# One gated block with convolution, chunked RWKV recurrence and feed-forward layers

A Trainium2 kernel in Tile, and a series of changes to it. Each change is traced through the code, then its result is given.

`wload` brings weights in by DMA in blocks of 128 columns and splits each into an F32R high and low part, and `wmul` sums three products per 128-row slice in a PSUM bank of tag `mm`. Four groups of two blocks go through `group_k`, `group_prep`, `group_solve`, `group_solve2`, `group_chain` and `group_post`, with the state carried from chunk to chunk in tiles of tag `S`. The strings in `WINDOWS` slot other work between these steps: `c` builds a convolution input and stores it in `z_d`, `t` applies the 31 taps and stores the result in `conv_d`, and `g` computes a gate. The convolution's mean and variance are taken in the last group; after the groups it is projected, and output and feed-forward matmuls follow. Pools with fixed slot counts per tag hold the tiles, and semaphores derived from tracked reads and writes order the engines, while `forward` and `issue_after` steer only the schedule.

## The inputs

The reference program's inputs, by name, type and shape:

~~~text
x: float32 [1, 512, 1024]
c: float32 [1, 1024]
w_ada: float32 [1, 1024, 6144]
b_ada: float32 [1, 6144]
g_norm1: float32 [1, 1024]
w_in: float32 [1, 1024, 7424]
conv_w: float32 [1, 31, 1024]
conv_b: float32 [1, 1024]
conv_ln_g: float32 [1, 1024]
conv_ln_b: float32 [1, 1024]
w_conv_pw: float32 [1, 1024, 1024]
b_conv_pw: float32 [1, 1024]
rwkv_mix: float32 [1, 3328]
rwkv_w0: float32 [1, 1024]
rwkv_w2: float32 [1, 64, 1024]
rwkv_a0: float32 [1, 1024]
rwkv_a2: float32 [1, 64, 1024]
rwkv_g2: float32 [1, 128, 1024]
rwkv_k_k: float32 [1, 1024]
rwkv_k_a: float32 [1, 1024]
rwkv_r_k: float32 [1, 16, 64]
rwkv_gn_g: float32 [1, 1024]
rwkv_gn_b: float32 [1, 1024]
w_rwkv_o: float32 [1, 1024, 1024]
w_out: float32 [1, 1024, 1024]
g_norm2: float32 [1, 1024]
w_ff1: float32 [1, 1024, 4096]
w_ff2: float32 [1, 4096, 1024]
g_final: float32 [1024]
~~~

## The kernel

This version passes the check below. Parts that the changes do not touch are left out, as marked.

~~~python
from contextlib import ExitStack, contextmanager
import concourse.bass as bass
import concourse.tile as tile
from concourse import mybir
from concourse._compat import with_exitstack
F32 = mybir.dt.float32
F32R = mybir.dt.float32r
AF = mybir.ActivationFunctionType
ALU = mybir.AluOpType
AX = mybir.AxisListType
PSUM = bass.MemoryType.PSUM
P = 128
T = 512
D = 1024
KC = 8
C = 64
NCH = 8
TAPS = 31
TQ, TG = 4, 8
WINDOWS = ("tctcgg|g", "tctcgg|tg", "tcgc|tggg", "tggg|ggg")
FORWARD = {
    "k": (10, 10, 10, 10), "solve": (127, 153, 48, -153), "window": (0, 7, -47, -43), "chain": (-98, 348, 51, 37),
    "post": (64, 3, 0, 359), "between": (49, 49, 49, 49), "norm": (300,), "silu": (-100,), "amid": (500,),
}
PREP_AT = (0, 6)
SOLVE_AT = (1, 13, 13, 13)
NORM_AT, NORM_STEP = 63, 9
POST_AT = 5
EARLY = 2
PAD = TAPS
ZW = PAD + T
ZS = T + TQ * (TG - 1)
KAPPA = 0.6065306597126334
VEC = {}
_n = 0
for _name, _w in (
    ("c", 8), ("b_ada", 48), ("g_norm1", 8), ("conv_b", 8), ("ln_g", 8), ("ln_b", 8), ("b_pw", 8),
    ("mix", 26), ("w0", 8), ("a0", 8), ("k_k", 8), ("k_a", 8), ("r_k", 8), ("gn_g", 8), ("gn_b", 8),
    ("g_norm2", 8), ("g_final", 8), ("conv_w", 8 * TQ * TG),
):
    VEC[_name] = (_n, _w)
    _n += _w
NVEC = _n
CST = {}
# ... lines 45 to 48 left out
NCST = _n
@with_exitstack
def tile_block(ctx: ExitStack, tc: tile.TileContext, xT, vec, cst, x0, w_ada, w_in, w2a2, g2w,
               w_pw, w_o, w_out, w_ff1, w_ff2, out):
    nc = tc.nc
    sb = ctx.enter_context(tc.tile_pool(name="sb", bufs=1))
    pools = {}
    ps = ctx.enter_context(tc.tile_pool(name="ps", bufs=1, space=PSUM))
    dve, act, pool, pe = nc.vector, nc.scalar, nc.gpsimd, nc.tensor
    cnt = [0]
    def nm(s):
        cnt[0] += 1
        return f"{s}{cnt[0]}"
    @contextmanager
    def forward(section, g=0, shift=True):
        off = FORWARD[section][g]
        if not off:
            yield
            return
        with tc.high_priority(offset=off):
            a = tc.cur_priority
            yield
            n = tc.cur_priority - a
        if shift:
            tc.cur_priority += n
    A2 = {"BK", "Pt", "s4", "X", "tm", "TT", "kk", "co", "w2t"}
    def t2k(shape=(P, T), dt=F32, tag="t2k", bufs=9):
        home = sb if tag == "t2k" else pools["A2" if tag in A2 else "A"]
        return home.tile(list(shape), dt, name=nm(tag), tag=tag, bufs=bufs)
    def b8(dt=F32, shape=(P, 4, T)):
        return sb.tile(list(shape), dt, name=nm("b8"), tag="b8", bufs=4)
    def g8(dt=F32, shape=(P, 4, T)):
        return pools["B"].tile(list(shape), dt, name=nm("g8"), tag="g8", bufs=8)
    def psum(tag, bufs, shape=(P, T), name=None):
        return ps.tile(list(shape), F32, name=nm(name or tag), tag=tag, bufs=bufs)
    def pmisc(shape=(P, T), name="misc"):
        return psum("misc", 2, shape, name)
    vt = sb.tile([P, NVEC], F32, name="vt")
    ct = sb.tile([P, NCST - P], F32, name="ct")
    def V(name, j=0, w=1):
        o = VEC[name][0] + j
        return vt[:, o:o + w]
    def K(name):
        o, w = CST[name]
        return ct[:, o:o + w]
    ident, gmask, blk32, stk = (K(n) for n in ("ident", "gmask", "blk32", "stk"))
    ones = sb.tile([P, P], F32, name="ones")
    pool.memset(ones, 1.0)
    cmask = sb.tile([P, T], F32, name="cmask")
# ... lines 98 to 100 left out
    cols = sb.tile([P, 136], F32, name="cols")
# ... lines 102 to 110 left out
    def ada_sum(m, half, pieces, alloc, home):
        c0 = m * D + half * 512
        acc = home.tile([P, 512], F32, name=nm("asum"), tag="asum", bufs=2)
        kc, first = 0, True
        for n in pieces:
            wa = alloc(n)
            nc.sync.dma_start(wa, w_ada[kc * P:(kc + n) * P, c0:c0 + 512].rearrange("(k p) c -> p k c", p=P))
            for i in range(n):
                if first:
                    dve.tensor_scalar(acc, wa[:, i, :], csil[:, kc:kc + 1], None, ALU.mult)
                    first = False
                else:
                    dve.scalar_tensor_tensor(acc, wa[:, i, :], csil[:, kc:kc + 1], acc, ALU.mult, ALU.add)
                kc += 1
        return acc
    def ada_col(m, half, acc):
        pc, b = pmisc((P, 4)), m * 8 + half * 4
        for j in range(4):
            pe.matmul(pc[:, j:j + 1], acc[:, j * P:(j + 1) * P], ones[:, 0:1], start=True, stop=True)
        dve.tensor_tensor(ada[:, b:b + 4], pc, V("b_ada", b, 4), ALU.add)
    def rms_sum(src, ssum, kc):
        if kc == 0:
            act.activation(ssum, src, AF.Square)
        else:
            sq = sb.tile([P, T], F32, name=nm("nsq"), tag="nsq", bufs=2)
            act.activation(sq, src, AF.Square)
            dve.tensor_tensor(ssum, ssum, sq, ALU.add)
    def bcast_rows(dst, rows):
        for q in range(4):
            pe.matmul(dst[:, q * P:(q + 1) * P], e4[:, q, :], rows, start=True, stop=True)
    def rms_rows(pq, sq, start, stop):
        for q in range(4):
            pe.matmul(pq[32 * q:32 * q + 32, :], ones[:, 0:32], sq[:, q * P:(q + 1) * P], start=start, stop=stop,
                      tile_position=(0, 32 * q))
    def rms_finish(ssum, ei):
        pq = pmisc((P, P))
        rms_rows(pq, ssum, True, True)
        return rms_tail(pq, ei)
    def rms_tail(pq, ei):
        rt = sb.tile([P, P], F32, name=nm("nrm"), tag="nrm", bufs=1)
        act.activation(rt, pq, AF.Sqrt, scale=1.0 / D, bias=eps[:, ei:ei + 1])
        dve.reciprocal(rt, rt)
        pr = pmisc((P, T), "rmsb")
        bcast_rows(pr, rt)
        return pr
    def pair(al=None):
        t = [(al or b8)(F32R) for _ in range(2)]
        return lambda kc: t[kc // 4][:, kc % 4, :]
    last, last_low, dense_log = [None], [None], []
    def wload(src, r0, c0, own=None):
        raw = sb.tile([P, KC, P], F32, name=nm("raw"), tag="raw", bufs=2)
        nc.sync.dma_start(raw, src[r0:r0 + D, c0:c0 + P].rearrange("(k p) c -> p k c", p=P))
        wH, wL = ((own or sb).tile([P, KC, P], F32R, name=nm(n), tag="e" + n if own else n, bufs=2) for n in ("wH", "wL"))
        act.copy(wH, raw)
        last_low[0] = pool.tensor_tensor(wL, raw, wH, ALU.subtract)
        return wH, wL, raw
    def wmul(w, aH, aL):
        wH, wL, raw = w
        acc, steps = psum("mm", 3), []
        for kc in range(KC):
            steps.append(pe.matmul(acc, wH[:, kc, :], aH(kc), start=kc == 0, stop=False))
            steps.append(pe.matmul(acc, wH[:, kc, :], aL(kc), start=False, stop=False))
            steps.append(pe.matmul(acc, wL[:, kc, :], aH(kc), start=False, stop=kc == KC - 1))
        last[0] = steps[-1]
        dense_log.append(steps)
        return acc
    def dense(src, r0, c0, aH, aL):
        return wmul(wload(src, r0, c0), aH, aL)
    def after_dense():
        return tc.issue_after(last[0].ins)
    @contextmanager
    def amid(n, d=-1):
        with forward("amid", shift=False), tc.issue_after(dense_log[d][n].ins):
            yield
    def shift_mul(raw, col, eng):
        with tc.issue_after(last_low[0].ins):
            eng.tensor_tensor(raw, raw, col.unsqueeze(2).to_broadcast([P, KC, P]), ALU.mult)
        return raw
    def chunk_sum(raw):
        red = t2k((P, P))
        dve.reduce_sum(red, raw.rearrange("p k c -> p c k"), AX.X)
        return red
    def shift_col(dst, raw, col, eng):
        red = chunk_sum(shift_mul(raw, col, eng))
        with after_dense():
            pe.matmul(dst, red, ones[:, 0:1], start=True, stop=True)
    def w_in_block(c0):
        return dense(w_in, 0, c0, hH, hL)
    def shifted(acc, dst, j):
        act.activation(dst, acc, AF.Copy, scale=mix1[:, j:j + 1])
        dve.scalar_tensor_tensor(dst[:, 1:T], acc[:, 0:T - 1], V("mix", j), dst[:, 1:T], ALU.mult, ALU.add)
    stM = ExitStack()
    mid = stM.enter_context(tc.tile_pool(name="mid", bufs=1))
    st0 = ExitStack()
    start = st0.enter_context(tc.tile_pool(name="start", bufs=1))
    order = ExitStack()
    order.enter_context(tc.manual_schedule())
    xt = [start.tile([P, 4, T], F32, name=nm("xb"), tag="xb", bufs=2) for i in range(2)]
# ... lines 209 to 215 left out
    def wa_load(m, half, pieces, homes=()):
        c0, kc, r = m * D + half * 512, 0, []
        for n in pieces:
            wa = homes[kc // 4][:, kc % 4:kc % 4 + n] if homes else start.tile([P, n, 512], F32, name=nm("wa"), tag="wa", bufs=5)
            nc.sync.dma_start(wa, w_ada[kc * P:(kc + n) * P, c0:c0 + 512].rearrange("(k p) c -> p k c", p=P))
            r += [wa[:, i, :] for i in range(n)]
            kc += n
        return r
    def wa_sum(acc, rows, kcs, first=False):
        for kc in kcs:
            if first:
                dve.tensor_scalar(acc, rows[kc], csil[:, kc:kc + 1], None, ALU.mult)
                first = False
            else:
                dve.scalar_tensor_tensor(acc, rows[kc], csil[:, kc:kc + 1], acc, ALU.mult, ALU.add)
    def wa_acc():
        return start.tile([P, 512], F32, name=nm("asum"), tag="asum", bufs=2)
    def wa_cols(pc, w, col):
        for j in range(4):
            pe.matmul(pc[:, j:j + 1], w[:, j * P:(j + 1) * P], col, start=True, stop=True)
    def warm(n):
        t = psum("ch", 2)
        for i in range(n):
            pe.matmul(t[:, 0:P], ones, cmask[:, 0:P], start=True, stop=True)
    gal = lambda dt: start.tile([P, 4, T], dt, name=nm("g8"), tag="g8", bufs=4)
    gH, gL = pair(gal), pair(gal)
    early = [D, 0, D + P, P]
    ew = [tuple((sb if n < 2 and i < 2 else start).tile([P, KC, P], dt, name=nm("ew"), tag=tag if n < 2 and i < 2 else "e" + tag,
# ... lines 244 to 246 left out
    eacc_p = [psum("mm", 3) for i in range(3)] + [psum("Y", 1)]
    def early_load(half):
        for (wH, wL, raw), c0 in zip(ew, early):
            nc.sync.dma_start(raw[:, half * 4:half * 4 + 4], w_in[half * 512:half * 512 + 512, c0:c0 + P].rearrange("(k p) c -> p k c", p=P))
    def early_high(i, half):
        k = slice(half * 4, half * 4 + 4)
        act.copy(ew[i][0][:, k], ew[i][2][:, k])
    def early_low(i, half, eng):
        wH, wL, raw = ew[i]
        k = slice(half * 4, half * 4 + 4)
        eng.tensor_tensor(wL[:, k], raw[:, k], wH[:, k], ALU.subtract)
    def early_mul(i, kcs):
        (wH, wL, raw), acc = ew[i], eacc_p[i]
        for kc in kcs:
            pe.matmul(acc, wH[:, kc, :], gH(kc), start=kc == 0, stop=False)
            pe.matmul(acc, wL[:, kc, :], gH(kc), start=False, stop=False)
            last[0] = pe.matmul(acc, wH[:, kc, :], gL(kc), start=False, stop=kc == KC - 1)
    def early_rows(kc):
        for i in range(4):
            early_mul(i, (kc,))
    def scale(half, pcs):
        b, o = slice(8 + half * 4, 12 + half * 4), slice(half * 4, half * 4 + 4)
        for i, pc in enumerate(pcs):
            dve.tensor_tensor(ada[:, b], pc, ada[:, b] if i else V("b_ada", 8 + half * 4, 4), ALU.add)
        dve.scalar_tensor_tensor(G1[:, o], ada[:, b], 1.0, V("g_norm1", half * 4, 4), ALU.add, ALU.mult)
    def scaled_high(kc):
        act.activation(gH(kc), x0f(kc), AF.Copy, scale=G1[:, kc:kc + 1])
    def scaled_low(kc):
        dve.scalar_tensor_tensor(gL(kc), x0f(kc), G1[:, kc:kc + 1], gH(kc), ALU.mult, ALU.subtract)
    def normed(kc):
        pool.tensor_tensor(x0f(kc), x0f(kc), rs, ALU.mult)
    pq = pmisc((P, P))
    for kc in range(KC):
        sq = sb.tile([P, T], F32, name=nm("nsq"), tag="nsq", bufs=2)
# ... lines 281 to 331 left out
    for kc in range(6):
        act.activation(w00[kc], w00[kc], AF.Copy, scale=csil[:, kc:kc + 1])
        if kc:
            pool.tensor_tensor(s00, s00 if kc > 1 else w00[0], w00[kc], ALU.add)
    dve.tensor_scalar(mix1, V("mix", 0, 26), -1.0, 1.0, ALU.mult, ALU.add)
    dve.tensor_scalar(ka1, V("k_a", 0, 8), -1.0, 1.0, ALU.mult, ALU.add)
    wa_sum(s01, w01, range(KC), True)
    wa_sum(s00, w00, (6, 7))
    eacc, zs = [], {}
    nc.sync.dma_start(ct[:, 512:], cst[:, 512:NCST - P])
    blk = start.tile([P, P], F32, name="blk")
    nc.sync.dma_start(blk, cst[:, NCST - P:])
    R0 = 2 * D
    pc = pmisc((P, 8))
    for i in range(4):
# ... lines 347 to 350 left out
        if i % 2:
            zs[i // 2] = mid.tile([P, ZW], F32, name=nm("z"), tag="z", bufs=2)
            pool.memset(zs[i // 2][:, 0:PAD], 0.0)
            ea = zs[i // 2][:, PAD:]
        else:
            ea = t2k()
        eacc.append(ea)
        if i < 3:
            act.copy(ea, eacc_p[i])
        if i < 2:
            lw = [] if i == 0 else lw
            lw.append(wload(w_in, 0, R0 + 3 * D + i * P, own=start if i else None))
    dve.tensor_tensor(ada[:, 0:8], pc, V("b_ada", 0, 8), ALU.add)
    hH, hL = pair(), pair()
    lacc = [psum("mm", 3) for i in range(2)]
    rows = []
    def h_row(kc):
        t = t2k()
        if kc % 2:
            act.activation(t, x0f(kc), AF.Identity, scale=G1[:, kc:kc + 1], bias=ada[:, kc:kc + 1])
        else:
            dve.tensor_scalar(t, x0f(kc), G1[:, kc:kc + 1], ada[:, kc:kc + 1], ALU.mult, ALU.add)
        rows.append(t)
    def low_rank_mul(i, kc):
        acc, (wH, wL, raw) = lacc[i], lw[i]
        pe.matmul(acc, wH[:, kc, :], hH(kc), start=kc == 0, stop=False)
        pe.matmul(acc, wL[:, kc, :], hH(kc), start=False, stop=False)
        last[0] = pe.matmul(acc, wH[:, kc, :], hL(kc), start=False, stop=kc == KC - 1)
    h_row(0)
    h_row(1)
    for kc in range(KC):
        act.copy(hH(kc), rows[kc])
        if kc + 2 < KC:
            h_row(kc + 2)
        dve.tensor_tensor(hL(kc), rows[kc], hH(kc), ALU.subtract)
        low_rank_mul(0, kc)
        if kc < 5:
            low_rank_mul(1, kc)
        if kc == 2:
            act.copy(eacc[3], eacc_p[3])
    for kc in range(5, KC):
        low_rank_mul(1, kc)
    order.close()
    blkr = mid.tile([P, P], F32R, name="blkr")
    act.copy(blkr, blk)
    csum = mid.tile([P, T], F32, name="csum")
    dram = ctx.enter_context(tc.tile_pool(name="dram", bufs=1, space=bass.MemoryType.DRAM))
    conv_d = [dram.tile([P, T], F32, name=f"conv{j}", tag=f"conv{j}") for j in range(KC)]
    z_d = [dram.tile([P, ZW], F32, name=f"z{j}", tag=f"z{j}") for j in range(KC)]
    def conv_out(p, z):
        nc.sync.dma_start(z_d[p], z)
    xwa = t2k()
    sgx = mid.tile([P, T], F32, name="sgx")
    shifted(lacc[0], xwa, 24)
    act.activation(xwa[0:64, :], xwa[0:64, :], AF.Tanh)
    XW, XA = (mid.tile([P, T], F32R, name=n) for n in ("XW", "XA"))
    low = t2k()
    act.copy(XW[0:64], xwa[0:64])
    act.copy(XA[64:128], xwa[64:128])
    dve.tensor_tensor(low[0:64], xwa[0:64], XW[0:64], ALU.subtract)
    dve.tensor_tensor(low[64:128], xwa[64:128], XA[64:128], ALU.subtract)
    act.copy(XW[64:128], low[0:64])
    act.copy(XA[0:64], low[64:128])
    shifted(lacc[1], sgx, 25)
# ... lines 415 to 420 left out
    for p in range(2):
        act.activation(eacc[2 * p], eacc[2 * p], AF.Sigmoid, bias=ecol[:, 2 * p:2 * p + 1])
        za = eacc[2 * p + 1]
        dve.scalar_tensor_tensor(za, za, ecol[:, 2 * p + 1:2 * p + 2], eacc[2 * p], ALU.add, ALU.mult)
        conv_out(p, zs[p])
    st0.close()
    def conv_in(p):
        acc_b = w_in_block(D + p * P)
        sz = t2k(tag="cv", bufs=2)
        act.activation(sz, acc_b, AF.Sigmoid)
        z = mid.tile([P, ZW], F32, name=nm("z"), tag="z", bufs=2)
        pool.memset(z[:, 0:PAD], 0.0)
        acc_a = w_in_block(p * P)
        dve.tensor_tensor(z[:, PAD:], acc_a, sz, ALU.mult)
        return z
    def conv_rows(p):
        zr = pools["A2"].tile([P, 4, ZS], F32, name=nm("zr"), tag="zr", bufs=1)
        src = z_d[p].rearrange("(q c) x -> c q x", c=32)
        for j in range(TQ):
            nc.sync.dma_start(zr[32 * j:32 * j + 32], src[:, :, j:j + ZS])
        wd = sb.tile([P, 4, TG, 32], F32, name=nm("raw"), tag="raw", bufs=2)
        w = V("conv_w", p * TQ * TG, TQ * TG).rearrange("p (q g) -> p q g", g=TG)
        for q in range(4):
            dve.tensor_tensor(wd[:, q], stk.unsqueeze(1).to_broadcast([P, TG, 32]), w[:, q].unsqueeze(2).to_broadcast([P, TG, 32]), ALU.mult)
        return zr, wd
    def conv_taps(p):
        zr, wd = conv_rows(p)
        acc, steps = psum("mm", 3), []
        for g in range(TG):
            for q in range(4):
                steps.append(pe.matmul(acc[32 * q:32 * q + 32], wd[:, q, g], zr[:, q, TQ * g:TQ * g + T], start=g == 0, stop=g == TG - 1,
                                       tile_position=(0, 32 * q)))
        last[0] = steps[-1]
        o = csum if p == 0 else sb.tile([P, T], F32, name=nm("nsq"), tag="nsq", bufs=2)
        act.activation(o, acc, AF.Identity, bias=V("conv_b", p))
        nc.sync.dma_start(conv_d[p], o)
        if p:
            pool.tensor_tensor(csum, csum, o, ALU.add)
    NB = 2
    yo_d = [dram.tile([P, T], F32, name=f"yo{j}", tag=f"yo{j}") for j in range(KC)]
    vb_d = [dram.tile([P, T], F32, name=f"vb{j}", tag=f"vb{j}") for j in range(KC)]
    def r3(ap):
        return ap.rearrange("p (c t) -> p c t", t=C)
    def atile(tag, shape, bufs=1):
        return pools["A2" if tag in A2 else "A"].tile(list(shape), F32, name=nm(tag), tag=tag, bufs=bufs)
    class Grp:
        pass
    def group_k(g):
        G = Grp()
        blocks = [g * NB + b for b in range(NB)]
        G.k, G.a, G.sg, G.vb = [], [], [], []
        pss = pmisc((P, NB, P), "ss")
        def low_rank(p):
            w2t = pools["A2"].tile([P, 2, P], F32, name=nm("w2t"), tag="w2t", bufs=1)
            nc.sync.dma_start(w2t, w2a2[:, :, p * P:(p + 1) * P])
            w2H = pools["A2"].tile([P, 2, P], F32R, name=nm("w2H"), tag="w2H", bufs=1)
            w2L = pools["A2"].tile([P, P], F32R, name=nm("w2L"), tag="w2L", bufs=1)
            act.copy(w2H, w2t)
            for i in range(2):
                o = slice(64 * i, 64 * i + 64)
                dve.tensor_tensor(w2L[o], w2t[o, i], w2H[o, i], ALU.subtract)
            with after_dense():
                pw, pa = pmisc(name="pw"), pmisc(name="pa")
                for i, (dst, X) in enumerate(((pw, XW), (pa, XA))):
                    o = slice(64 * i, 64 * i + 64)
                    pe.matmul(dst, w2H[:, i], X, start=True, stop=False)
                    pe.matmul(dst, w2L[o], X[o], start=False, stop=True)
            sg = t2k()
            act.activation(sg, pw, AF.Sigmoid, bias=V("w0", p))
            a = t2k()
            act.activation(a, pa, AF.Sigmoid, bias=V("a0", p))
            G.sg.append(sg)
            G.a.append(a)
        for b, p in enumerate(blocks):
            k = t2k(tag="kk", bufs=2)
            shifted(w_in_block(R0 + D + p * P), k, 8 + p)
            G.k.append(k)
            low_rank(p)
        for b, p in enumerate(blocks):
            sq = t2k()
            act.activation(sq, G.k[b], AF.Square, scale=V("k_k", p))
            with after_dense():
                for q in range(4):
                    pe.matmul(pss[32 * q:32 * q + 32, b, :], blk32, sq[:, q * P:(q + 1) * P], start=True, stop=True,
                              tile_position=(0, 32 * q))
        rn = t2k((P, NB, P), tag="rn", bufs=1)
        G.sqrt = act.activation(rn, pss, AF.Sqrt)
        dve.tensor_scalar(rn, rn, 1e-12, None, ALU.max)
        dve.reciprocal(rn, rn)
        G.rn = rn
        return G
    def group_prep(g, G):
        blocks = [g * NB + b for b in range(NB)]
        G.AR = atile("AR", (P, NB, NCH, 2 * C))
        G.UV = atile("UV", (P, NB, NCH, 2, C))
        G.bkT = atile("bkT", (P, NB, NCH, 2, C))
        G.G = atile("G", (P, NB, 2, NCH, P))
        G.PC = atile("PC", (P, NB, NCH), 2)
        Pts, Pis, BKs, kps = [], [], [], []
        for b, p in enumerate(blocks):
            cum = G.sg[b]
            dve.tensor_tensor_scan(cum, cmask, cum, 0.0, ALU.mult, ALU.add)
            Pt = atile("Pt", (P, NCH, C + 1), 2)
            pool.memset(Pt[:, :, 0:1], 1.0)
            with tc.issue_after(G.sqrt.ins):
# ... lines 526 to 532 left out
        def decay_k(b, p):
# ... lines 534 to 540 left out
            BK = atile("BK", (P, NCH, 3 * C), 2)
# ... lines 542 to 551 left out
        def load_r(b, p):
            r = t2k()
            shifted(w_in_block(R0 + p * P), r, p)
            return r
        def mul_r(b, p, r):
            dve.tensor_tensor(G.AR[:, b, :, C:2 * C], r3(r), Pts[b][:, :, 1:], ALU.mult)
            dve.scalar_tensor_tensor(r, r, V("r_k", p), kps[b], ALU.mult, ALU.mult)
        def load_v(b, p):
            v = t2k()
            shifted(w_in_block(R0 + 2 * D + p * P), v, 16 + p)
            return v
        def products(b, p, r, v):
            BK = BKs[b]
# ... lines 565 to 584 left out
            pool.tensor_tensor(rL, r, rH, ALU.subtract)
            G.bonus.append((rH, rL, v))
            pv = pmisc((P, 4, 2, C), "pv")
            for i in range(4):
# ... lines 589 to 592 left out
        rs, vs, G.bonus = [], [], []
        rs.append(load_r(0, blocks[0]))
        decay_k(0, blocks[0])
        mul_r(0, blocks[0], rs[0])
        vs.append(load_v(0, blocks[0]))
        decay_k(1, blocks[1])
        rs.append(load_r(1, blocks[1]))
        mul_r(1, blocks[1], rs[1])
        vs.append(load_v(1, blocks[1]))
        with amid(PREP_AT[0]):
            products(0, blocks[0], rs[0], vs[0])
        with (amid(PREP_AT[1]) if g < 2 else after_dense()):
            products(1, blocks[1], rs[1], vs[1])
        with after_dense():
            group_bonus(g, G, 0)
    def group_bonus(g, G, b):
        rH, rL, v = G.bonus[b]
        pb = pmisc(name="bonus")
        pe.matmul(pb, blkr, rH, start=True, stop=False)
        pe.matmul(pb, blkr, rL, start=False, stop=True)
        dve.tensor_tensor(v, pb, v, ALU.mult)
        nc.sync.dma_start(vb_d[g * NB + b], v)
    def group_solve(G):
        U = NB * NCH
        AD = atile("s4", (P, 2, NB, NCH, 32), 2)
# ... lines 618 to 621 left out
        AT = atile("s4", (P, 32, 32), 2)
        dve.transpose(AT, AD.rearrange("p h b c t -> p t (h b c)"))
        X = atile("X", (P, 32, 16))
        nc.sync.dma_start(X, x0.rearrange("p (t c) -> p t c", c=16))
        tmp = atile("tm", (P, 144))
        for s in range(31):
            n, w = 31 - s, s // 2 + 1
            tv = tmp[:, 0:n * w].rearrange("p (t c) -> p t c", c=w)
            dve.tensor_tensor(tv, AT[:, s + 1:32, s].unsqueeze(2).to_broadcast([P, n, w]),
                              X[:, s, 0:w].unsqueeze(1).to_broadcast([P, n, w]), ALU.mult)
            dve.tensor_tensor(X[:, s + 1:32, 0:w], X[:, s + 1:32, 0:w], tv, ALU.add)
        Xf = atile("s4", (P, 32, 16, 2), 2)
        act.copy(Xf[:, :, :, 0], X)
        dve.stream_shuffle(Xf[:, :, :, 1], X, [(i + 16) % 32 for i in range(32)])
        Xv = Xf.rearrange("p t c h -> p t (c h)")
        T1 = atile("s4", (P, 32, 32), 2)
        dve.transpose(T1.rearrange("p u c -> p c u"), Xv.rearrange("p t c -> p c t"))
        TT = atile("TT", (P, 32, 32))
        G.solved = dve.transpose(TT.rearrange("p u t -> p t u"), Xv)
        for q in range(4):
            d, e = q % 2, 1 - q // 2
            act.copy(G.G[32 * q:32 * q + 32, :, e, :, 32 * d:32 * d + 32],
                     TT[32 * q:32 * q + 32, 0:U, :].rearrange("p (b c) t -> p b c t", b=NB))
        G.T1, G.TT = T1, TT
    def group_solve2(G):
        U = NB * NCH
        T1, TT = G.T1, G.TT
        W = atile("s4", (P, U, 32), 2)
        pw = pmisc((P, U, 32), "sW")
        px = pmisc((P, NB, NCH, 32), "sX")
        for lo in (0, 64):
            e = 1 - lo // 64
            for u in range(U):
                pe.matmul(pw[lo + 32:lo + 64, u, :], G.G[lo:lo + 32, u // NCH, e, u % NCH, 32:64], T1[lo:lo + 32, u, :],
                          start=True, stop=True, tile_position=(lo, lo + 32))
            act.copy(W[lo + 32:lo + 64], pw[lo + 32:lo + 64])
            for u in range(U):
                pe.matmul(px[lo:lo + 32, u // NCH, u % NCH, :], W[lo + 32:lo + 64, u, :], TT[lo + 32:lo + 64, u, :],
                          start=True, stop=True, tile_position=(lo + 32, lo))
            act.copy(G.G[lo:lo + 32, :, e, :, 32:64], px[lo:lo + 32])
    def group_chain(G):
        Y = atile("Yt", (P, NCH // 2, NB, 2, C))
        S = None
        heads = [(b, e) for b in range(NB) for e in range(2)]
        for c in range(NCH):
            pf = psum("ch", 2, (P, NB, C))
            for b, e in heads:
                lo, ot = 64 * e, 64 * (1 - e)
                if S is not None:
                    pe.matmul(pf[ot:ot + 64, b, :], G.AR[lo:lo + 64, b, c, 0:C], S[lo:lo + 64, b, :],
                              start=True, stop=False)
                pe.matmul(pf[ot:ot + 64, b, :], G.G[lo:lo + 64, b, e, c, 0:C], G.UV[lo:lo + 64, b, c, e, :],
                          start=S is None, stop=True)
            Fs = atile("F", (P, NB, C), 2)
            act.copy(Fs, pf)
            pu = psum("ch", 2, (P, NB, C))
            for b, e in heads:
                ot = 64 * (1 - e)
                pe.matmul(pu[ot:ot + 64, b, :], G.G[ot:ot + 64, b, e, c, 0:C], Fs[ot:ot + 64, b, :],
                          start=True, stop=True)
            act.copy(G.UV[64:128, :, c, 0, :], pu[64:128])
            dve.tensor_copy(G.UV[0:64, :, c, 1, :], pu[0:64])
            if c < NCH - 1:
                pn = psum("ch", 2, (P, NB, C))
                for b, e in heads:
                    lo = 64 * e
                    pe.matmul(pn[lo:lo + 64, b, :], G.bkT[:, b, c, e, :], G.UV[:, b, c, e, :], start=True, stop=True)
                Sn = atile("S", (P, NB, C), 2)
                pcb = G.PC[:, :, c].unsqueeze(2).to_broadcast([P, NB, C])
                if S is None:
                    dve.tensor_tensor(Sn, pn, pcb, ALU.mult)
                else:
                    sp = atile("sp", (P, NB, C))
                    dve.tensor_tensor(sp, pn, S, ALU.add)
                    dve.tensor_tensor(Sn, sp, pcb, ALU.mult)
            if c % 2 == 1:
                py = psum("Y", 1, (P, NB, 2, C))
                for b in range(NB):
                    for cc in (c - 1, c):
                        o = py[64 * (cc % 2):64 * (cc % 2) + 64, b]
                        if cc:
                            pe.matmul(o, G.AR[:, b, cc, C:2 * C], Sd[cc % 3][:, b], start=True, stop=False)
                        for e in range(2):
                            pe.matmul(o[:, e, :], G.G[:, b, e, cc, C:2 * C], G.UV[:, b, cc, e, :], start=not cc, stop=not cc or e == 1)
                act.copy(Y[:, c // 2], py)
            if c < NCH - 1:
                S = Sn
                for e in range(2):
                    act.copy(Sd[(c + 1) % 3][64 * e:64 * e + 64, :, e, :], S[64 * e:64 * e + 64])
        return Y
    def group_post(g, G, Y):
        N = NCH * NB
        Yv = Y.rearrange("p c b e i -> p (c b e) i")
        st = atile("st", (P, 4, N))
        dve.reduce_sum(st[:, 0, :], Yv, AX.X)
        dve.tensor_scalar(st[:, 0, :], st[:, 0, :], 1.0 / C, None, ALU.mult)
        dve.tensor_tensor(Yv, Yv, st[:, 0, :].unsqueeze(2).to_broadcast([P, N, C]), ALU.subtract)
        sq = atile("sq", (P, N, C))
        act.activation(sq, Yv, AF.Square)
        dve.reduce_sum(st[:, 1, :], sq, AX.X)
        act.activation(st[:, 2, :], st[:, 1, :], AF.Sqrt, scale=1.0 / C, bias=eps[:, 2:3])
        dve.reciprocal(st[:, 3, :], st[:, 2, :])
        dve.tensor_tensor(Yv, Yv, st[:, 3, :].unsqueeze(2).to_broadcast([P, N, C]), ALU.mult)
        for b in range(NB):
            p = g * NB + b
            o = t2k(tag="vb", bufs=2)
            nc.sync.dma_start(o, vb_d[p])
            G.vb.append(o)
            pt = pmisc(name="post")
            for c in range(NCH // 2):
                pe.transpose(pt[:, c * P:(c + 1) * P], Y[:, c, b].rearrange("p e i -> p (e i)"), ident)
            dve.scalar_tensor_tensor(o, pt, V("gn_g", p), o, ALU.mult, ALU.add)
            g2t = sb.tile([P, P], F32, name=nm("nrm"), tag="nrm", bufs=1)
            nc.sync.dma_start(g2t, g2w[:, p * P:(p + 1) * P])
            pg = pmisc(name="g2")
            pe.matmul(pg, g2t, sgx, start=True, stop=True)
            dve.scalar_tensor_tensor(o, o, V("gn_b", p), pg, ALU.add, ALU.mult)
            if g < 3:
                nc.sync.dma_start(yo_d[p], o)
    stA, stA2 = ExitStack(), ExitStack()
    pools["A"] = stA.enter_context(tc.tile_pool(name="rwkv", bufs=1))
    pools["A2"] = stA2.enter_context(tc.tile_pool(name="rwkv2", bufs=1))
    GT0 = R0 + 3 * D + 2 * P
    gate_d = [dram.tile([P, T], F32, name=f"gate{j}", tag=f"gate{j}") for j in range(16)]
    def gate_in(j):
        t = t2k(tag="cv", bufs=2)
        act.activation(t, w_in_block(GT0 + j * P), AF.Sigmoid)
        nc.sync.dma_start(gate_d[j], t)
    def gate_out(j):
        t = t2k()
        nc.sync.dma_start(t, gate_d[j])
        return t
    def window(items):
        for kind in items:
            if kind == "g":
                gate_in(next(blocks_g))
                continue
            if kind == "t":
                conv_taps(next(blocks_t))
                continue
            j = next(blocks_c)
            conv_out(j, conv_in(j))
    blocks_c, blocks_g, blocks_t = iter(range(2, 8)), iter(range(16)), iter(range(8))
    Sd = [pools["A"].tile([P, NB, 2, C], F32, name=f"Sd{i}") for i in range(3)]
    for t in Sd:
        pool.memset(t, 0.0)
    with forward("k", 0):
        G = group_k(0)
    group_prep(0, G)
    for g in range(4):
        with forward("solve", g):
            group_solve(G)
        win = WINDOWS[g].split("|")
        lnb = 4 if g == 3 else 1
        for i in range(lnb):
            with forward("window", g):
                window(win[0][i:i + 1])
            if i == 0:
                with after_dense():
                    group_bonus(g, G, 1)
        if g == 3:
            with forward("norm"):
                steps = sum(dense_log[-3:], [])
                pm = pmisc(name="mean")
                pe.matmul(pm, ones, csum, start=True, stop=True)
# ... lines 787 to 790 left out
                for j in range(KC):
                    ct8.append(t2k())
                    nc.sync.dma_start(ct8[j], conv_d[j])
                for j in range(KC):
                    t = ct8[j]
                    pool.tensor_tensor(t, t, mean, ALU.subtract)
                    sq = sb.tile([P, T], F32, name=nm("nsq"), tag="nsq", bufs=2)
                    act.activation(sq, t, AF.Square)
                    with tc.issue_after(steps[min(NORM_AT + j * NORM_STEP, len(steps) - 1)].ins):
                        rms_rows(pq, sq, j == 0, j == KC - 1)
                plr = sb.tile([P, T], F32, name=nm("nsq"), tag="nsq", bufs=2)
                act.copy(plr, rms_tail(pq, 1))
        with forward("window", g):
            window(win[0][lnb:])
        with amid(SOLVE_AT[g]):
            group_solve2(G)
        if g == 3:
            stA2.close()
        with forward("chain", g):
            Y = group_chain(G)
        if g == 3:
            break
        with forward("between", g):
            window(win[1])
        with forward("k", g + 1):
            Gn = group_k(g + 1)
        group_prep(g + 1, Gn)
        with forward("post", g):
            group_post(g, G, Y)
        G = Gn
    window(win[1])
    stC = ExitStack()
    cpool = stC.enter_context(tc.tile_pool(name="convh", bufs=1))
    cal = lambda dt: cpool.tile([P, 4, T], dt, name=nm("c8"), tag="c8", bufs=4)
    cH, cL = pair(cal), pair(cal)
    with forward("silu"):
        for j in range(KC):
            t = ct8[j]
# ... lines 829 to 832 left out
    adac = lambda n: cpool.tile([P, n, 512], F32, name=nm("adac"), tag="adac", bufs=2)
    for j in range(KC):
# ... lines 835 to 837 left out
        acc = dense(w_pw, 0, j * P, cH, cL)
        dve.scalar_tensor_tensor(gt, acc, V("b_pw", j), gt, ALU.add, ALU.mult)
        nc.sync.dma_start(gate_d[j], gt)
        if j in (0, 2):
# ... lines 842 to 864 left out
    pools["B"] = ctx.enter_context(tc.tile_pool(name="late", bufs=1))
    adan = lambda n: pools["B"].tile([P, n, 512], F32, name=nm("adaw"), tag="adaw", bufs=2)
    mH, mL = pair(g8), pair(g8)
    x1t = [pools["B"].tile([P, 4, T], F32, name=nm("x1"), tag="x1", bufs=2) for i in range(2)]
# ... lines 869 to 889 left out
    for j in range(KC):
# ... lines 891 to 897 left out
        if j == 3:
# ... lines 899 to 902 left out
            for f in range(EARLY):
                raw = pools["B"].tile([P, KC, P], F32, name=nm("kraw"), tag="kraw", bufs=EARLY)
                nc.sync.dma_start(raw, w_ff1[:, f * P:(f + 1) * P].rearrange("(k p) c -> p k c", p=P))
                reds.append(shift_mul(raw, ada[:, 24:32], pool))
    rH, rL = pair(g8), pair(g8)
    def relu2(f, src, bias=None):
        t = t2k()
        if bias is None:
            act.activation(t, src, AF.Relu)
        else:
            act.activation(t, src, AF.Relu, bias=bias)
        dve.tensor_tensor(t, t, t, ALU.mult)
        act.copy(rH(f), t)
        dve.tensor_tensor(rL(f), t, rH(f), ALU.subtract)
# ... lines 917 to 964 left out
    for half in range(2):
# ... lines 966 to 972 left out
        sq = sb.tile([P, 256], F32, name=nm("nsq"), tag="nsq", bufs=2)
# ... lines 974 to 979 left out
        rt = sb.tile([P, 64], F32, name=nm("nrm"), tag="nrm", bufs=1)
# ... lines 981 to 993 left out
_INS = ["xT", "vec", "cst", "x0", "w_ada", "w_in", "w2a2", "g2w", "w_pw", "w_o", "w_out", "w_ff1", "w_ff2"]
# ... lines 995 to 997 left out
    def put(name, a):
        o, w = CST[name]
        c[:, o:o + w] = a
# ... lines 1001 to 1011 left out
def _layout(inputs):
    import numpy as np
    def col(a):
        return np.asarray(a).reshape(-1, P).T
    I = {k: np.asarray(v) for k, v in inputs.items()}
# ... lines 1017 to 1031 left out
def kernel(**inputs):
# ... lines 1033 to 1038 left out
    for name in _INS:
        a = np.ascontiguousarray(laid[name])
        arrays[f"in_{name}_dram"] = a
        args.append(nc.dram_tensor(f"in_{name}_dram", a.shape, mybir.dt.from_np(a.dtype), kind="ExternalInput").ap())
    args.append(nc.dram_tensor("out_0_dram", (D, T), F32, kind="ExternalOutput").ap())
# ... lines 1044 to 1048 left out
~~~

## The check

Each version is built for the chip and then run in the instruction-level simulator with its race detector on. The run must end, and the outputs must be finite and agree with the reference within bounds. A version can fail by a data race (a PSUM bank conflict among them), a semaphore race, a deadlock, NaN or inf, wrong values, a read of memory that it has not written, or a refusal by the build. The simulator fills memory that was never written with NaN and refuses most reads of bytes that still belong to an earlier tile. Tile gives a tile its slot at its first write; tiles of one tag take their slots in the order in which the code first writes them, while other ready work may be reordered; a deadlock over slots is found when the kernel is built.

## Change 1, to the kernel above

~~~diff
--- before.py
+++ after.py
@@ -691,9 +691,8 @@
                 if S is None:
                     dve.tensor_tensor(Sn, pn, pcb, ALU.mult)
                 else:
-                    sp = atile("sp", (P, NB, C))
-                    dve.tensor_tensor(sp, pn, S, ALU.add)
-                    dve.tensor_tensor(Sn, sp, pcb, ALU.mult)
+                    dve.tensor_tensor(Sn, pn, S, ALU.add)
+                    dve.tensor_tensor(Sn, Sn, pcb, ALU.mult)
             if c % 2 == 1:
                 py = psum("Y", 1, (P, NB, 2, C))
                 for b in range(NB):
~~~

The sum of `pn` and `S` in `group_chain` is now written directly into `Sn` and multiplied by `pcb` in place, and the separate `sp` tile is removed. Two things are to be checked: whether `Sn`, whose slot is now taken at the add, never shares bytes with an `S` that is still to be read, and whether the in-place multiply reads the finished sum element by element.

`Sn = atile("S", (P, NB, C), 2)` gives tag `S` two slots, and `S = Sn` makes that tile the next trip's `S`. When the add of trip c writes `Sn`, `S` is the tile of trip c-1 and holds the other slot. The slot being taken held the tile of trip c-2, or at c = 1 the previous group's last tile if there is one. Its readers are, at most, its own in-place multiply and the `Sd` copies of its trip, and the `pf` matmuls and add of the next trip. All stand earlier in the code and none needs the new `Sn`. The release waits only for that tile's accesses, so `Sn` and a live `S` never share bytes and no circle forms.

The add takes one PSUM input, `pn`, and stores fp32, the dtype `sp` had. The multiply names `Sn` as output and first input with one pattern, so each element is replaced from its own value. The Trainium skill ("VectorE: DVE Perf Modes") gives `tensor_tensor` no two-port mode, so no half runs ahead. It also asks for a semaphore on a same-engine read after write, and the tracked write of `Sn` supplies that edge. The multiply reads finished sums.

Verdict: it passes the check.

Result: the version passed the check.

## Change 2, on top of change 1

~~~diff
--- before.py
+++ after.py
@@ -20,7 +20,7 @@
 WINDOWS = ("tctcgg|g", "tctcgg|tg", "tcgc|tggg", "tggg|ggg")
 FORWARD = {
     "k": (10, 10, 10, 10), "solve": (127, 153, 48, -153), "window": (0, 7, -47, -43), "chain": (-98, 348, 51, 37),
-    "post": (64, 3, 0, 359), "between": (49, 49, 49, 49), "norm": (300,), "silu": (-100,), "amid": (500,),
+    "post": (64, 3, 0, 359), "between": (49, 49, 49, 49), "norm": (300,), "silu": (-100,), "amid": (500,), "rows": (300,),
 }
 PREP_AT = (0, 6)
 SOLVE_AT = (1, 13, 13, 13)
@@ -29,7 +29,8 @@
 EARLY = 2
 PAD = TAPS
 ZW = PAD + T
-ZS = T + TQ * (TG - 1)
+TH = T // 2
+ZS = TH + TQ * (TG - 1)
 KAPPA = 0.6065306597126334
 VEC = {}
 _n = 0
@@ -71,6 +72,7 @@
             n = tc.cur_priority - a
         if shift:
             tc.cur_priority += n
+    rows_of = [None]
     A2 = {"BK", "Pt", "s4", "X", "tm", "TT", "kk", "co", "w2t"}
     def t2k(shape=(P, T), dt=F32, tag="t2k", bufs=9):
         home = sb if tag == "t2k" else pools["A2" if tag in A2 else "A"]
@@ -434,23 +436,29 @@
         dve.tensor_tensor(z[:, PAD:], acc_a, sz, ALU.mult)
         return z
     def conv_rows(p):
-        zr = pools["A2"].tile([P, 4, ZS], F32, name=nm("zr"), tag="zr", bufs=1)
-        src = z_d[p].rearrange("(q c) x -> c q x", c=32)
-        for j in range(TQ):
-            nc.sync.dma_start(zr[32 * j:32 * j + 32], src[:, :, j:j + ZS])
-        wd = sb.tile([P, 4, TG, 32], F32, name=nm("raw"), tag="raw", bufs=2)
+        src, zr = z_d[p].rearrange("(q c) x -> c q x", c=32), []
+        for half in range(2):
+            zr.append(pools["A2"].tile([P, 4, ZS], F32, name=nm("zr"), tag="zr", bufs=2))
+            for j in range(TQ):
+                o = j + half * TH
+                nc.sync.dma_start(zr[half][32 * j:32 * j + 32], src[:, :, o:o + ZS])
+        wd = pools["A2"].tile([P, 4, TG, 32], F32, name=nm("wd"), tag="wd", bufs=1)
         w = V("conv_w", p * TQ * TG, TQ * TG).rearrange("p (q g) -> p q g", g=TG)
         for q in range(4):
             dve.tensor_tensor(wd[:, q], stk.unsqueeze(1).to_broadcast([P, TG, 32]), w[:, q].unsqueeze(2).to_broadcast([P, TG, 32]), ALU.mult)
         return zr, wd
     def conv_taps(p):
-        zr, wd = conv_rows(p)
-        acc, steps = psum("mm", 3), []
-        for g in range(TG):
-            for q in range(4):
-                steps.append(pe.matmul(acc[32 * q:32 * q + 32], wd[:, q, g], zr[:, q, TQ * g:TQ * g + T], start=g == 0, stop=g == TG - 1,
-                                       tile_position=(0, 32 * q)))
-        last[0] = steps[-1]
+        zr, wd = rows_of[0]
+        acc = psum("mm", 3)
+        for half in range(2):
+            o = slice(half * TH, half * TH + TH)
+            for g in range(TG):
+                for q in range(4):
+                    last[0] = pe.matmul(acc[32 * q:32 * q + 32, o], wd[:, q, g], zr[half][:, q, TQ * g:TQ * g + TH], start=g == 0,
+                                        stop=g == TG - 1, tile_position=(0, 32 * q))
+        if p + 1 < KC:
+            with forward("rows", shift=False):
+                rows_of[0] = conv_rows(p + 1)
         o = csum if p == 0 else sb.tile([P, T], F32, name=nm("nsq"), tag="nsq", bufs=2)
         act.activation(o, acc, AF.Identity, bias=V("conv_b", p))
         nc.sync.dma_start(conv_d[p], o)
@@ -649,15 +657,18 @@
         W = atile("s4", (P, U, 32), 2)
         pw = pmisc((P, U, 32), "sW")
         px = pmisc((P, NB, NCH, 32), "sX")
-        for lo in (0, 64):
-            e = 1 - lo // 64
-            for u in range(U):
+        los = ((0, 1), (64, 0))
+        for u in range(U):
+            for lo, e in los:
                 pe.matmul(pw[lo + 32:lo + 64, u, :], G.G[lo:lo + 32, u // NCH, e, u % NCH, 32:64], T1[lo:lo + 32, u, :],
                           start=True, stop=True, tile_position=(lo, lo + 32))
+        for lo, e in los:
             act.copy(W[lo + 32:lo + 64], pw[lo + 32:lo + 64])
-            for u in range(U):
+        for u in range(U):
+            for lo, e in los:
                 pe.matmul(px[lo:lo + 32, u // NCH, u % NCH, :], W[lo + 32:lo + 64, u, :], TT[lo + 32:lo + 64, u, :],
                           start=True, stop=True, tile_position=(lo + 32, lo))
+        for lo, e in los:
             act.copy(G.G[lo:lo + 32, :, e, :, 32:64], px[lo:lo + 32])
     def group_chain(G):
         Y = atile("Yt", (P, NCH // 2, NB, 2, C))
@@ -696,11 +707,12 @@
             if c % 2 == 1:
                 py = psum("Y", 1, (P, NB, 2, C))
                 for b in range(NB):
-                    for cc in (c - 1, c):
-                        o = py[64 * (cc % 2):64 * (cc % 2) + 64, b]
+                    os = [(cc, py[64 * (cc % 2):64 * (cc % 2) + 64, b]) for cc in (c - 1, c)]
+                    for cc, o in os:
                         if cc:
                             pe.matmul(o, G.AR[:, b, cc, C:2 * C], Sd[cc % 3][:, b], start=True, stop=False)
-                        for e in range(2):
+                    for e in range(2):
+                        for cc, o in os:
                             pe.matmul(o[:, e, :], G.G[:, b, e, cc, C:2 * C], G.UV[:, b, cc, e, :], start=not cc, stop=not cc or e == 1)
                 act.copy(Y[:, c // 2], py)
             if c < NCH - 1:
@@ -715,9 +727,10 @@
         dve.reduce_sum(st[:, 0, :], Yv, AX.X)
         dve.tensor_scalar(st[:, 0, :], st[:, 0, :], 1.0 / C, None, ALU.mult)
         dve.tensor_tensor(Yv, Yv, st[:, 0, :].unsqueeze(2).to_broadcast([P, N, C]), ALU.subtract)
-        sq = atile("sq", (P, N, C))
-        act.activation(sq, Yv, AF.Square)
-        dve.reduce_sum(st[:, 1, :], sq, AX.X)
+        for i in range(0, N, N // 2):
+            sq = t2k((P, N // 2, C))
+            act.activation(sq, Yv[:, i:i + N // 2], AF.Square)
+            dve.reduce_sum(st[:, 1, i:i + N // 2], sq, AX.X)
         act.activation(st[:, 2, :], st[:, 1, :], AF.Sqrt, scale=1.0 / C, bias=eps[:, 2:3])
         dve.reciprocal(st[:, 3, :], st[:, 2, :])
         dve.tensor_tensor(Yv, Yv, st[:, 3, :].unsqueeze(2).to_broadcast([P, N, C]), ALU.mult)
@@ -764,6 +777,7 @@
     Sd = [pools["A"].tile([P, NB, 2, C], F32, name=f"Sd{i}") for i in range(3)]
     for t in Sd:
         pool.memset(t, 0.0)
+    rows_of[0] = conv_rows(0)
     with forward("k", 0):
         G = group_k(0)
     group_prep(0, G)
~~~

Convolution rows are split into halves and loaded one block ahead through `rows_of`, matmuls in `group_solve2` and `group_chain` are reordered, and `group_post` squares in two pieces. Two things are to be checked: whether `z_d[p + 1]` has been written, for every `p`, before `conv_taps(p)` traces `conv_rows(p + 1)`, and whether each `start=True` on a shared bank leaves every unfinished accumulation in `acc` and `py` intact.

Before the groups, `conv_out(p, zs[p])` writes `z_d[0]` and `z_d[1]`, and `blocks_c` hands out 2 to 7, one per `c`. Each `t` runs `conv_taps(p)`, which now traces `conv_rows(p + 1)`. In group 0, `tctc` reads `z_d[1]`, writes 2, reads 2, writes 3. In group 1, `tctc` reads 3, writes 4, reads 4, writes 5, and the `t` after the bar reads 5. Group 2 is `tcgc`: its first `t` is `conv_taps(5)`, which loads `z_d[6]`, and only the following `c` runs `conv_out(6, ...)`.

Those eight DMAs out of `z_d[6]` have no earlier writer to wait for; the later store can only be ordered behind them. They read memory never written, which the simulator holds as NaN. The first place fails at `z_d[6]`.

The second place holds. In `acc` the four `q` lie in separate quadrants, and half 1 starts after half 0's sums have stopped. In `py` the two `cc` fill separate pairs of quadrants, and each `b` finishes before the next starts.

Verdict: it produces NaN or inf.

Result: the version produced NaN or inf.

~~~text
NonfiniteError: z6_562 has 36352 nan elements, 100%
~~~

## Change 3, to the kernel above

~~~diff
--- before.py
+++ after.py
@@ -649,15 +649,18 @@
         W = atile("s4", (P, U, 32), 2)
         pw = pmisc((P, U, 32), "sW")
         px = pmisc((P, NB, NCH, 32), "sX")
-        for lo in (0, 64):
-            e = 1 - lo // 64
-            for u in range(U):
+        los = ((0, 1), (64, 0))
+        for u in range(U):
+            for lo, e in los:
                 pe.matmul(pw[lo + 32:lo + 64, u, :], G.G[lo:lo + 32, u // NCH, e, u % NCH, 32:64], T1[lo:lo + 32, u, :],
                           start=True, stop=True, tile_position=(lo, lo + 32))
+        for lo, e in los:
             act.copy(W[lo + 32:lo + 64], pw[lo + 32:lo + 64])
-            for u in range(U):
+        for u in range(U):
+            for lo, e in los:
                 pe.matmul(px[lo:lo + 32, u // NCH, u % NCH, :], W[lo + 32:lo + 64, u, :], TT[lo + 32:lo + 64, u, :],
                           start=True, stop=True, tile_position=(lo + 32, lo))
+        for lo, e in los:
             act.copy(G.G[lo:lo + 32, :, e, :, 32:64], px[lo:lo + 32])
     def group_chain(G):
         Y = atile("Yt", (P, NCH // 2, NB, 2, C))
~~~

In `group_solve2` the matmuls of the two partition halves are interleaved over `u`, and the copies to `W` and `G.G` follow each complete loop. Two things are to be checked: whether the interleaved `start=True` matmuls into `pw` and `px` keep to separate quadrants or finished columns, and whether columns 32:64 of `G.G` are overwritten only after the first loop has read them.

`pw` and `px` each take 16 × 32 × 4 = 2048 bytes per partition, one bank. In the first loop `lo` 0 writes partitions 32:64 and `lo` 64 writes 96:128, quadrants 1 and 3. In the second loop the outputs are 0:32 and 64:96, quadrants 0 and 2. Every matmul has `start=True, stop=True` and its own columns at `u`. The Trainium skill ("PSUM — Partial Sum Buffer") says such a start clears bits, not data, in the bank's written quadrants. The partner's quadrant is untouched, and the other columns of its own quadrant are finished sums to which nothing is added. Every value survives the interleaving.

`los` holds the pairs (0, 1) and (64, 0), which are what `e = 1 - lo // 64` gave. The first loop reads `G.G[lo:lo + 32, ...]` at columns 32:64, and the last copy overwrites them from `px[lo:lo + 32]`. That part of `px` needs `W[lo + 32:lo + 64]`, whose copy needs all 16 first-loop matmuls of that `lo`. Each link is a tracked read after write, and the other `lo` uses other partitions. The overwrite follows every read.

Verdict: it passes the check.

Result: the version passed the check.

## Change 4, on top of change 3

~~~diff
--- before.py
+++ after.py
@@ -20,7 +20,7 @@
 WINDOWS = ("tctcgg|g", "tctcgg|tg", "tcgc|tggg", "tggg|ggg")
 FORWARD = {
     "k": (10, 10, 10, 10), "solve": (127, 153, 48, -153), "window": (0, 7, -47, -43), "chain": (-98, 348, 51, 37),
-    "post": (64, 3, 0, 359), "between": (49, 49, 49, 49), "norm": (300,), "silu": (-100,), "amid": (500,),
+    "post": (64, 3, 0, 359), "between": (49, 49, 49, 49), "norm": (300,), "silu": (-100,), "amid": (500,), "rows": (300,),
 }
 PREP_AT = (0, 6)
 SOLVE_AT = (1, 13, 13, 13)
@@ -29,7 +29,8 @@
 EARLY = 2
 PAD = TAPS
 ZW = PAD + T
-ZS = T + TQ * (TG - 1)
+TH = T // 2
+ZS = TH + TQ * (TG - 1)
 KAPPA = 0.6065306597126334
 VEC = {}
 _n = 0
@@ -71,6 +72,7 @@
             n = tc.cur_priority - a
         if shift:
             tc.cur_priority += n
+    rows_of, written, done = [None], [0], [0]
     A2 = {"BK", "Pt", "s4", "X", "tm", "TT", "kk", "co", "w2t"}
     def t2k(shape=(P, T), dt=F32, tag="t2k", bufs=9):
         home = sb if tag == "t2k" else pools["A2" if tag in A2 else "A"]
@@ -399,6 +401,7 @@
     z_d = [dram.tile([P, ZW], F32, name=f"z{j}", tag=f"z{j}") for j in range(KC)]
     def conv_out(p, z):
         nc.sync.dma_start(z_d[p], z)
+        written[0] = p + 1
     xwa = t2k()
     sgx = mid.tile([P, T], F32, name="sgx")
     shifted(lacc[0], xwa, 24)
@@ -434,23 +437,33 @@
         dve.tensor_tensor(z[:, PAD:], acc_a, sz, ALU.mult)
         return z
     def conv_rows(p):
-        zr = pools["A2"].tile([P, 4, ZS], F32, name=nm("zr"), tag="zr", bufs=1)
-        src = z_d[p].rearrange("(q c) x -> c q x", c=32)
-        for j in range(TQ):
-            nc.sync.dma_start(zr[32 * j:32 * j + 32], src[:, :, j:j + ZS])
-        wd = sb.tile([P, 4, TG, 32], F32, name=nm("raw"), tag="raw", bufs=2)
+        src, zr = z_d[p].rearrange("(q c) x -> c q x", c=32), []
+        for half in range(2):
+            zr.append(pools["A2"].tile([P, 4, ZS], F32, name=nm("zr"), tag="zr", bufs=2))
+            for j in range(TQ):
+                o = j + half * TH
+                nc.sync.dma_start(zr[half][32 * j:32 * j + 32], src[:, :, o:o + ZS])
+        wd = pools["A2"].tile([P, 4, TG, 32], F32, name=nm("wd"), tag="wd", bufs=1)
         w = V("conv_w", p * TQ * TG, TQ * TG).rearrange("p (q g) -> p q g", g=TG)
         for q in range(4):
             dve.tensor_tensor(wd[:, q], stk.unsqueeze(1).to_broadcast([P, TG, 32]), w[:, q].unsqueeze(2).to_broadcast([P, TG, 32]), ALU.mult)
         return zr, wd
+    def next_rows(p):
+        if rows_of[0] is None and p < written[0]:
+            with forward("rows", shift=False):
+                rows_of[0] = conv_rows(p)
     def conv_taps(p):
-        zr, wd = conv_rows(p)
-        acc, steps = psum("mm", 3), []
-        for g in range(TG):
-            for q in range(4):
-                steps.append(pe.matmul(acc[32 * q:32 * q + 32], wd[:, q, g], zr[:, q, TQ * g:TQ * g + T], start=g == 0, stop=g == TG - 1,
-                                       tile_position=(0, 32 * q)))
-        last[0] = steps[-1]
+        zr, wd = rows_of[0]
+        acc = psum("mm", 3)
+        for half in range(2):
+            o = slice(half * TH, half * TH + TH)
+            for g in range(TG):
+                for q in range(4):
+                    last[0] = pe.matmul(acc[32 * q:32 * q + 32, o], wd[:, q, g], zr[half][:, q, TQ * g:TQ * g + TH], start=g == 0,
+                                        stop=g == TG - 1, tile_position=(0, 32 * q))
+        if p + 1 < KC:
+            with forward("rows", shift=False):
+                rows_of[0] = conv_rows(p + 1)
         o = csum if p == 0 else sb.tile([P, T], F32, name=nm("nsq"), tag="nsq", bufs=2)
         act.activation(o, acc, AF.Identity, bias=V("conv_b", p))
         nc.sync.dma_start(conv_d[p], o)
@@ -694,17 +707,17 @@
                 if S is None:
                     dve.tensor_tensor(Sn, pn, pcb, ALU.mult)
                 else:
-                    sp = atile("sp", (P, NB, C))
-                    dve.tensor_tensor(sp, pn, S, ALU.add)
-                    dve.tensor_tensor(Sn, sp, pcb, ALU.mult)
+                    dve.tensor_tensor(Sn, pn, S, ALU.add)
+                    dve.tensor_tensor(Sn, Sn, pcb, ALU.mult)
             if c % 2 == 1:
                 py = psum("Y", 1, (P, NB, 2, C))
                 for b in range(NB):
-                    for cc in (c - 1, c):
-                        o = py[64 * (cc % 2):64 * (cc % 2) + 64, b]
+                    os = [(cc, py[64 * (cc % 2):64 * (cc % 2) + 64, b]) for cc in (c - 1, c)]
+                    for cc, o in os:
                         if cc:
                             pe.matmul(o, G.AR[:, b, cc, C:2 * C], Sd[cc % 3][:, b], start=True, stop=False)
-                        for e in range(2):
+                    for e in range(2):
+                        for cc, o in os:
                             pe.matmul(o[:, e, :], G.G[:, b, e, cc, C:2 * C], G.UV[:, b, cc, e, :], start=not cc, stop=not cc or e == 1)
                 act.copy(Y[:, c // 2], py)
             if c < NCH - 1:
@@ -719,9 +732,10 @@
         dve.reduce_sum(st[:, 0, :], Yv, AX.X)
         dve.tensor_scalar(st[:, 0, :], st[:, 0, :], 1.0 / C, None, ALU.mult)
         dve.tensor_tensor(Yv, Yv, st[:, 0, :].unsqueeze(2).to_broadcast([P, N, C]), ALU.subtract)
-        sq = atile("sq", (P, N, C))
-        act.activation(sq, Yv, AF.Square)
-        dve.reduce_sum(st[:, 1, :], sq, AX.X)
+        for i in range(0, N, N // 2):
+            sq = t2k((P, N // 2, C))
+            act.activation(sq, Yv[:, i:i + N // 2], AF.Square)
+            dve.reduce_sum(st[:, 1, i:i + N // 2], sq, AX.X)
         act.activation(st[:, 2, :], st[:, 1, :], AF.Sqrt, scale=1.0 / C, bias=eps[:, 2:3])
         dve.reciprocal(st[:, 3, :], st[:, 2, :])
         dve.tensor_tensor(Yv, Yv, st[:, 3, :].unsqueeze(2).to_broadcast([P, N, C]), ALU.mult)
@@ -760,14 +774,16 @@
                 gate_in(next(blocks_g))
                 continue
             if kind == "t":
-                conv_taps(next(blocks_t))
+                conv_taps(done[0])
                 continue
             j = next(blocks_c)
             conv_out(j, conv_in(j))
-    blocks_c, blocks_g, blocks_t = iter(range(2, 8)), iter(range(16)), iter(range(8))
+            next_rows(done[0])
+    blocks_c, blocks_g = iter(range(2, 8)), iter(range(16))
     Sd = [pools["A"].tile([P, NB, 2, C], F32, name=f"Sd{i}") for i in range(3)]
     for t in Sd:
         pool.memset(t, 0.0)
+    next_rows(0)
     with forward("k", 0):
         G = group_k(0)
     group_prep(0, G)
~~~

Half-length convolution rows are prefetched through `next_rows` and `conv_taps`, with `written` and `done` as block counters; the chain and post steps are also rearranged. Two things are to be checked: whether `done[0]` names the next unprocessed block at every `conv_taps` call, so that each `conv_d[p]` is written, and whether `rows_of[0]` always holds that block's rows, loaded after its `z_d[p]` was written.

`done` starts as `[0]`, and no statement in `conv_taps`, `next_rows`, `conv_out` or `window` assigns `done[0]`. The strings in `WINDOWS` hold 2 + 3 + 2 + 1 = 8 letters `t`, and each runs `conv_taps(done[0])`, that is `conv_taps(0)`. All eight calls store to `conv_d[0]`, and `conv_d[1]` to `conv_d[7]` get no store from them. In group 3 the `norm` section issues `nc.sync.dma_start(ct8[j], conv_d[j])` for `j` from 0 to 7. The load at `j` = 1 is the first whose source was never written, so it reads the simulator's NaN. The first place fails at `conv_d[1]`.

At the second place, `z_d[0]` and `z_d[1]` are stored before `next_rows(0)`, so no row is loaded early. Yet every call leaves `conv_rows(1)` in `rows_of[0]`, so calls two to eight filter block 1's rows under `p` = 0. With `p == 0` they also overwrite `csum` and skip its addition. That second fault yields finite wrong numbers, seen only when outputs are compared, so the NaN load is met first.

Verdict: it produces NaN or inf.

Result: the version produced NaN or inf.

~~~text
NonfiniteError: conv1_549 has 65536 nan elements, 100%
~~~
